# A change to a kernel

A Trainium2 kernel in raw Bass. Each change is traced through the code before it is run; then its result is given, and at the end why.

## The inputs

From the reference program:

~~~python
D_MODEL = 1024
BATCH = 1
SEQ = 512
DEPTH = 1
HEAD_DIM = 64
NSA_HEADS = 8
NSA_KV_HEADS = 2
NSA_GROUP = NSA_HEADS // NSA_KV_HEADS
SB_HEADS = 8
CMP_LEN = 32
CMP_STRIDE = 16
CMP_HIDDEN = 256
SEL_LEN = 64
SEL_TOPK = 4
WINDOW = 512
Q_BLOCK = 128
N_BUCKETS = 32
MAX_DISTANCE = 128
D_FF = 4 * D_MODEL
EPS = 1e-6
NEG = -1e30
FORCE_BONUS = 1e4
NSA_Q_W = NSA_HEADS * HEAD_DIM
NSA_KV_W = NSA_KV_HEADS * HEAD_DIM
SB_W = SB_HEADS * HEAD_DIM
SPLITS = (NSA_Q_W, 6 * NSA_KV_W, 3 * NSA_HEADS, 3 * SB_W, 2 * D_MODEL)
IN_COLS = sum(SPLITS)
kernel_name = 'hybrid_nsa_stickbreaking_block'
_drawn_inputs = setup_inputs
def setup_inputs(seed: int = 0) -> dict:
    key = jax.random.key(seed)
    ks = jax.random.split(key, 20)
    def nrm(k, shape, scale):
        return jax.random.normal(k, shape, jnp.float32) * scale
    flat_in = CMP_LEN * HEAD_DIM
    return {
        'x': nrm(ks[0], (BATCH, SEQ, D_MODEL), 1.0),
        'norm_attn': 1.0 + nrm(ks[1], (DEPTH, D_MODEL), 0.1),
        'w_in': nrm(ks[2], (DEPTH, D_MODEL, IN_COLS), D_MODEL ** -0.5),
        'rel_bias': nrm(ks[3], (N_BUCKETS, NSA_HEADS), 0.5),
        'cmp_k_pe': nrm(ks[4], (DEPTH, CMP_LEN, HEAD_DIM), 0.1),
        'cmp_k_w1': nrm(ks[5], (DEPTH, flat_in, CMP_HIDDEN), flat_in ** -0.5),
        'cmp_k_b1': nrm(ks[6], (DEPTH, CMP_HIDDEN), 0.02),
        'cmp_k_w2': nrm(ks[7], (DEPTH, CMP_HIDDEN, HEAD_DIM), CMP_HIDDEN ** -0.5),
        'cmp_v_pe': nrm(ks[8], (DEPTH, CMP_LEN, HEAD_DIM), 0.1),
        'cmp_v_w1': nrm(ks[9], (DEPTH, flat_in, CMP_HIDDEN), flat_in ** -0.5),
        'cmp_v_b1': nrm(ks[10], (DEPTH, CMP_HIDDEN), 0.02),
        'cmp_v_w2': nrm(ks[11], (DEPTH, CMP_HIDDEN, HEAD_DIM), CMP_HIDDEN ** -0.5),
        'w_up_nsa': nrm(ks[12], (DEPTH, NSA_Q_W, D_MODEL), NSA_Q_W ** -0.5),
        'w_up_sb': nrm(ks[13], (DEPTH, SB_W, D_MODEL), SB_W ** -0.5),
        'w_out': nrm(ks[14], (DEPTH, D_MODEL, D_MODEL), D_MODEL ** -0.5),
        'norm_mlp': 1.0 + nrm(ks[15], (DEPTH, D_MODEL), 0.1),
        'w_ff1': nrm(ks[16], (DEPTH, D_MODEL, D_FF), D_MODEL ** -0.5),
        'w_ff2': nrm(ks[17], (DEPTH, D_FF, D_MODEL), D_FF ** -0.5),
        'norm_final': 1.0 + nrm(ks[18], (D_MODEL,), 0.1),
    }
def setup_inputs(seed=0):
    import zlib
    import numpy as np
    out = dict(_drawn_inputs(seed))
    spreads = {}
    factors = {'cmp_k_pe': 24.838, 'cmp_k_b1': 64.0, 'cmp_v_pe': 3.828, 'cmp_v_b1': 8.0}
    for name, (base, spread) in spreads.items():
        noise = np.random.default_rng([zlib.crc32(name.encode()), seed]).standard_normal(out[name].shape)
        drawn = base * np.exp(spread * noise) if base else spread * noise
        out[name] = __import__('jax').numpy.asarray(drawn.astype(out[name].dtype))
    for name, factor in factors.items():
        out[name] = (out[name] * factor).astype(out[name].dtype)
    return out
~~~

## The kernel

This version passes the check below. Parts that the changes do not touch are left out, as marked.

~~~python
import math
from contextlib import ExitStack
import numpy as np
import concourse.bass as bass
from concourse import mybir
F32 = mybir.dt.float32
F32R = mybir.dt.float32r
BF16 = mybir.dt.bfloat16
U32 = mybir.dt.uint32
ALU = mybir.AluOpType
ACT = mybir.ActivationFunctionType
AX = mybir.AxisListType
P = 128
T = 512
D = 1024
KT = D // P
RT = T // P
# ... lines 18 to 20 left out
HG = H // G
PAIRS = 4
# ... lines 23 to 25 left out
CI = CL * DH // P
NB = T // 64
TOPK = 4
BUCKETS = 32
FT = 4 * D // P
# ... lines 31 to 36 stand in the diff
FORCE = 1e4
P_CK, P_CV, P_V, P_KS, P_KW, P_QN = 0, 1, 2, 4, 5, 6
P_SV, P_SQK, P_GM = 10, 14, 22
# ... lines 40 to 48 stand in the diff
GM_SB = 4
UNITS = PAIRS * 2 * G * RT
SB_BEFORE = [24, 8] + [12] * 6
SB_BEHIND = [12, 4] + [0] * 6
NS_AHEAD = 8
NS_LAST = 9
NS_PRODUCTS = [0, 0, 24 - NS_AHEAD] + [2, 4, 3, 4, 4, 4, 3, 4] * 7 + [2, 4, 3, 4, 4] + [8, 6, 4, 0, 0]
# ... lines 56 to 63 left out
def bank_plan():
    order = [(("pan", 0), 0), (("pan", 1), 1), (("v", 0), 2), (("v", 1), 3), ("rms", 6), ("vec0", 7), (("v", 2), 4),
# ... lines 66 to 79 left out
    order += [(("osb", p), 6) for p in range(PAIRS)]
    order += [(("gm", i), 6 if i > GM_SB and i % 2 == 0 else 7) for i in range(16)]
    order += [(("s", u), u % 3) for u in range(UNITS)]
    order += [(("t", u), 3 + u % 2) for u in range(UNITS)]
    order += [(("ons", p), 5) for p in range(PAIRS)]
    for n in range(KT):
# ... lines 86 to 93 stand in the diff
    for name, b in order:
        assert name not in use, name
        use[name] = (b, seen.get(b, 0))
        seen[b] = seen.get(b, 0) + 1
    return use
USE = bank_plan()
GATE_STEPS = gate_steps()
def panel_product(p):
    if P_V <= p < P_V + 2:
        return "v", RT - 1
    if P_SV <= p < P_SV + RING:
        return "pan", p - RING
    if p < P_GM:
        return "pan", p
    if p < P_UP:
        return "gm", p - P_GM
    if p < P_OUT:
# ... lines 111 to 128 stand in the diff
    return p, bg // G, bg % G, r, run
def block_kernel(nc, xT, panels, w_gn, norms, rel_bias, pe, w1, b1, w2, onehot, cst, outT):
    with ExitStack() as ctx:
        top = [nc.sbuf_base + (-nc.sbuf_base) % 64]
        fence = ctx.enter_context(nc.sbuf_tensor("arena", [P, (nc.sbuf_usable_end - top[0] - 256) // 4], F32))
        limit = nc.sbuf_usable_end
        def place(name, shape, dt=F32, at=None):
            size = int(np.prod(shape[1:])) * (2 if dt == BF16 else 4)
            size += (-size) % 64
            start = top[0] if at is None else at
            if at is None:
                top[0] += size
            assert start + size <= limit, (name, start + size - limit)
            return nc.alloc_sbuf_tensor_at(name, shape, dt, offset=start)
        def sem(name):
            return ctx.enter_context(nc.semaphore(name))
        whi = place("whi", [P, RING, 8, P], F32R)
        at_wlo = top[0]
        wlo = place("wlo", [P, RING, 8, P], F32R)
        wraw = [place(f"wraw{i}", [P, 8, P], at=at_wlo + 4096 * i) for i in range(RING)]
        rstd_b = place("rstd_b", [P, T])
        tmp_at = top[0]
        tmp = place("tmp", [P, 2, T])
        ones = place("ones", [P, P])
        nrm = place("nrm", [P, 3, KT])
        epsc = place("epsc", [P, 1])
        onec = place("onec", [P, 1])
        after_kept = top[0]
# ... lines 157 to 162 left out
        at_sbq = top[0]
# ... lines 164 to 167 left out
        at_sbv = top[0]
# ... lines 169 to 247 left out
        def with_suffix(name, at, at_sx):
            n = (at_sx - at) // 4
            t = place(name, [P, n + P], F32R, at=at)
            first = t[:, 2 * T:2 * T + P]
# ... lines 252 to 261 left out
        def probs_tile(run, r):
# ... lines 263 to 265 left out
            last = t[:, RT, P * r:P * r + P]
            return bass.AP(last.tensor, last.offset, [list(last.ap[0]), [-(T + P), r + 1], [1, P]])
        gm2 = place("gm2", [P, 16 - GM_IN_ATT, T], at=at_g)
        mx = [place(f"mx{i}", [P, T], at=at_sbk + 16384 + 2048 * i) for i in range(4)]
        x_res = place("x_res", [P, KT, T], at=at_sbk)
        h2h = place("h2h", [P, KT, T], F32R, at=at_q)
# ... lines 272 to 277 stand in the diff
        full = [sem(f"bank{i}_full") for i in range(8)]
        free = [sem(f"bank{i}_free") for i in range(8)]
        def where(name):
            return name if isinstance(name, list) else USE[name]
        def claim(eng, name):
            b, n = where(name)
            if not (isinstance(n, int) and n == 0):
                eng.wait_ge(free[b], n)
            return bank[b]
        def filled(ins, name):
            ins.then_inc(full[where(name)[0]], 1)
        def result(eng, name):
            b, n = where(name)
            eng.wait_ge(full[b], n + 1)
            return bank[b]
        def emptied(ins, name):
            ins.then_inc(free[where(name)[0]], 1)
        def stored(eng, name):
            b, n = where(name)
            eng.wait_ge(free[b], n + 1)
        x_in = [sem(f"x_in{i}") for i in range(KT)]
        small_in, table_in, cst_in, gn_in, cmp_in = sem("norms_in"), sem("bias_table_in"), sem("constants_in"), sem("gate_weights_in"), sem("cmp_weights_in")
        vec_out, dt_in, x2_in = sem("bias_out"), sem("bias_rows_in"), [sem("cmp_k_tokens_in"), sem("cmp_v_tokens_in")]
        hank_in, xres_in, out_sem = [sem(f"bias_in{i}") for i in range(PAIRS)], sem("residual_in"), sem("out_written")
        w_in = [sem(f"panel_in{i}") for i in range(RING)]
        sv_in = [sem(f"stick_value_panel_in{c}") for c in range(RING)]
        w_hi, w_lo, w_used = sem("panel_hi"), sem("panel_lo"), sem("panel_low_half_used")
        zero_done = sem("zero_halves")
        first_in, first_hi, first_lo = sem("first_half_panel_in"), sem("first_half_panel_hi"), sem("first_half_panel_lo")
        set_done, cast_done = sem("memsets"), sem("const_casts")
        h_hi, h_lo, sq_done, sqs_done = sem("h_hi"), sem("h_lo"), sem("sq_done"), sem("sqsum_done")
        rst, gn_split, gate_st = sem("rstd_ready"), sem("gate_weights_split"), sem("branch_gate_steps")
        t_in, t_hi = sem("scaled_in_bank"), sem("scaled_hi")
        bm_done, hid_act, kc_cp, kc_split = sem("block_matrices"), sem("hidden_gelu"), sem("kc_copied"), sem("kc_split")
        c_bias, c_min, c_sub, c_exp, c_pready, c_link = sem("cmp_bias"), sem("cmp_min"), sem("cmp_less_min"), sem("cmp_exp"), sem("cmp_probs"), sem("cmp_links")
        q_twice, k_twice = sem("stick_queries_twice"), sem("keys_twice")
        zc, ze, zl, zs = sem("z_clamped"), sem("z_exp"), sem("z_log"), sem("softplus")
        zh, zlo, c_acc = sem("softplus_hi"), sem("softplus_lo"), sem("stick_sums")
        o_hi, qm_done = sem("mixer_out_hi"), sem("masked_queries")
# ... lines 317 to 329 stand in the diff
        def stick_pv_done(eng, h):
            result(eng, ("osb", h // 2))
        def sparse_pv_done(eng, run):
            p, br = divmod(run // 2, 2)
            if br:
                result(eng, ("ons", p))
            else:
                eng.wait_ge(s_pv, p + 1)
        def token_pairs(eng, i):
            stored(eng, ("pan", i))
            for g in range(G):
                src = ckv[64 * g:64 * g + 64, i, :]
                eng.dma_start(x2[i][0:64, g, :], src).then_inc(x2_in[i], 16)
                eng.dma_start(x2[i][64:128, g, 0:T - 1], src[:, 1:T]).then_inc(x2_in[i], 16)
        def output(eng, t, n):
            eng.wait_ge(y_fin, KT * t + n + 1)
            eng.dma_start(outT[:, n, HALF[t]], x_res[:, n, HALF[t]]).then_inc(out_sem, 16)
        block = ctx.enter_context(nc.Block())
        @block.sync
        def _(sp):
            def panel(p, i=0):
                if p >= RING:
                    sp.wait_ge(w_used, p - RING + 1 + RING * i)
                sp.dma_start(wraw[p % RING][:], panels[p + RING * i].rearrange("p (k m) -> p k m", k=8)).then_inc(w_in[p % RING], 16)
            def panel_loop(first, last):
                rounds = (last - first) // RING
                with sp.Fori(0, rounds) as i:
                    for j in range(RING):
                        panel(first + j, i)
                for p in range(first + RING * rounds, last):
                    panel(p)
# ... lines 361 to 386 left out
            sp.dma_start(cstb[:], cst[:, 0:2 * P + 2 * T]).then_inc(cst_in, 16)
            sp.dma_start(tables[:], cst[:, 3 * P + 2 * T:]).then_inc(cst_in, 16)
# ... lines 389 to 392 left out
            for c in range(RING):
                sp.dma_start(svraw[c][:], panels[P_SV + c].rearrange("p (k m) -> p k m", k=8)).then_inc(sv_in[c], 16)
            for p in range(P_SQK, P_SQK + RING):
                sp.wait_ge(w_used, p - 2 * RING + 1)
                sp.dma_start(wraw[p % RING][:], panels[p].rearrange("p (k m) -> p k m", k=8)).then_inc(w_in[p % RING], 16)
            panel_loop(P_SQK + RING, P_GM + GM_SB + 4)
            for q in range(PAIRS):
                if q == 2:
                    panel(P_GM + GM_SB + 4)
                stick_pv_done(sp, H - 1 if q >= 2 else H - 3)
                sp.dma_start(hank[:, q], bass.AP(vf.tensor, 3 * P + 2 * T * q, [[1, P], [HG * 2 * T, G], [1, T]])).then_inc(hank_in[q], 16)
            panel_loop(P_GM + GM_SB + 5, P_UP + RING)
            sparse_pv_done(sp, 4 * PAIRS - 1)
# ... lines 406 to 412 stand in the diff
            sp.wait_ge(out_sem, 16 * 2 * KT)
# ... lines 414 to 420 stand in the diff
                ins.then_inc(w_lo, 1)
            for got, done, half in ((first_hi, first_lo, slice(0, 4)), (w_hi, w_lo, slice(4, 8))):
                pool.wait_ge(got, 1)
                nc.gpsimd.tensor_tensor(wlo[:, 0, half], wraw[0][:, half], whi[:, 0, half].bitcast(F32), ALU.subtract).then_inc(done, 1)
            for p in range(RING, P_SV):
                low(p)
            for c in range(RING):
                pool.wait_ge(w_hi, P_SV + c + 1)
# ... lines 429 to 439 stand in the diff
            A = nc.scalar.activation
            def exp_and_ln():
                nc.scalar.preload_act_table_set("natural_log_exp_and_others")
            exp_and_ln()
            act.dma_start(nrm[:], norms).then_inc(small_in, 16)
# ... lines 445 to 454 stand in the diff
                if half == 0:
                    act.wait_ge(w_in[s], landed(p))
                    result(act, panel_product(p - RING))
# ... lines 458 to 469 stand in the diff
            act.wait_ge(small_in, 16)
            for k in range(KT):
                if k == 3:
                    first_half(1, w_in[0], w_hi)
# ... lines 474 to 476 left out
                A(hh[:, k], xs[:, k], ACT.Copy, scale=nrm[:, 0, k:k + 1]).then_inc(h_hi, 1)
                if k == 0:
                    first_half(0, first_in, first_hi)
            for c in range(2):
                act.wait_ge(w_in[P_V + c], 16)
                A(vw_h[:, :, P * c:P * c + P], wraw[P_V + c][:], ACT.Copy).then_inc(w_hi, 1)
            act.wait_ge(gn_in, 16)
            A(vw_h[:, :, 2 * P:VW], gns[:], ACT.Copy).then_inc(gn_split, 1)
            for k in range(KT):
                if k >= 2:
                    act.wait_ge(sqs_done, k - 1)
                A(sqt[:, k % 2], xs[:, k], ACT.Square).then_inc(sq_done, 1)
# ... lines 489 to 588 left out
            for i in range(UNITS + 5):
# ... lines 590 to 608 left out
                if i >= 16 and i % 16 == 4:
                    p = i // 16 - 1
                    A(qn[0][:, p], result(act, ("ons", p))[:], ACT.Copy).then_inc(o_hi, 1)
# ... lines 612 to 618 left out
            for n in range(KT):
                act.wait_ge(mxs, n + 1)
                A(hh[:, n], mx[2 * (n % 2)][:], ACT.Copy).then_inc(m_hi, 1)
                split(P_UP + n + RING)
            for n in range(KT):
                stored(act, ("out", n))
                A(h2h[:, n], x_res[:, n], ACT.Copy, scale=nrm[:, 1, n:n + 1]).then_inc(h2hi, 1)
# ... lines 626 to 656 stand in the diff
            for t in range(2):
                c = HALF[t]
                for n in range(4):
                    stored(act, ("end", t, n))
                    act.wait_ge(y_ss, 4 * t + n + 3)
                    A(fin_sq[:, n % 2, c], x_res[:, 4 + n, c], ACT.Square).then_inc(y_sq, 1)
                ps = result(act, ("rms3", t))
                if t == 0:
                    act.wait_ge(r_lo, FT)
                emptied(A(tmp[:, 0, c], ps[:, c], ACT.Ln, bias=epsc[:], scale=1.0 / D), ("rms3", t))
                stored(act, ("rms3", t))
                A(tmp[:, 0, c], tmp[:, 0, c], ACT.Exp, scale=-0.5).then_inc(rs3, 1)
# ... lines 669 to 671 left out
        def _(dve):
# ... lines 673 to 719 left out
            for i in range(2):
                dve.wait_ge(x2_in[i], 16 * 4)
                for g in range(G):
                    src = x2[i][:, g, :]
                    row = src.ap[0]
# ... lines 725 to 793 left out
            def cmp_probs(r):
# ... lines 795 to 807 left out
                row = c_s[:].ap[0]
# ... lines 809 to 933 left out
            for n in range(KT):
# ... lines 935 to 944 left out
                V.tensor_tensor(a[:], a[:], b[:], ALU.add).then_inc(mxs, 1)
                dve.wait_ge(m_hi, n + 1)
                V.tensor_tensor(hl[:, n], a[:], hh[:, n].bitcast(F32), ALU.subtract).then_inc(m_lo, 1)
            dve.wait_ge(xres_in, 16 * RING)
            def add_sq(n, sq, acc, got, done):
# ... lines 950 to 952 left out
                else:
                    dve.wait_ge(done, n)
                    V.tensor_tensor(acc, acc, sq, ALU.add).then_inc(done, 1)
            for n in range(KT):
                ps = result(dve, ("out", n))
                ins = V.tensor_tensor(x_res[:, n], ps[:], x_res[:, n], ALU.add)
                emptied(ins, ("out", n))
                dve.wait_ge(h2hi, n + 1)
# ... lines 961 to 993 stand in the diff
                dve.wait_ge(rs3, t + 1)
                for n in range(KT):
                    V.scalar_tensor_tensor(out=x_res[:, n, c], in0=x_res[:, n, c], scalar=nrm[:, 2, n:n + 1], in1=tmp[:, 0, c],
                                           op0=ALU.mult, op1=ALU.mult).then_inc(y_fin, 1)
# ... lines 998 to 1001 left out
                    emptied(V.tensor_tensor(x_res[:, 4 + n, c], ps[:, c], x_res[:, 4 + n, c], ALU.add), ("end", t, n))
# ... lines 1003 to 1008 left out
        def _(pe_):
            M = nc.tensor.matmul
            def three(out, lh, ll, rh, rl, start, stop, **kw):
                M(out, ll, rh, start=start, stop=False, **kw)
# ... lines 1013 to 1019 stand in the diff
                        k, a = divmod(m, 3)
                    else:
                        a, k = divmod(m, KT)
                    if m == 0:
                        claim(pe_, name)
                    if m == 0 and p == 0:
                        pe_.wait_ge(first_lo, 1)
                    if m == (12 if p == 0 else 0):
                        pe_.wait_ge(w_lo, p + 1 + more)
                    if ready and a == 0:
# ... lines 1030 to 1036 stand in the diff
            def stick_values(r):
                pe_.wait_ge(w_lo, P_SV + RING)
                o = claim(pe_, ("sv", r))
                rows = slice(P * r, P * r + P)
                for k in range(KT):
# ... lines 1042 to 1044 left out
                    if r == RT - 1 and k >= KT - 2:
                        low.then_inc(w_used, 1)
                        mid.then_inc(w_used, 1)
# ... lines 1048 to 1052 left out
            def rounded(k):
                pe_.wait_ge([first_hi, w_hi][k // 4], 1)
# ... lines 1055 to 1195 left out
            def gate_products(first, count):
                while count:
# ... lines 1198 to 1200 left out
                    first, count = first + n, count - n
# ... lines 1202 to 1309 left out
            for i in range(0, UNITS + 5, 2):
# ... lines 1311 to 1313 left out
                products = sum(NS_PRODUCTS[i:i + 2])
# ... lines 1315 to 1324 left out
            with pe_.Fori(0, KT // RING) as i:
                for n in range(RING):
                    p = P_UP + n
                    s = p % RING
                    for m, (oh, ol) in enumerate((qn, (sq_h, sq_l))):
# ... lines 1330 to 1335 left out
                        if m == 1:
                            low.then_inc(w_used, 1)
# ... lines 1338 to 1351 left out
            for n in range(2):
                panel(P_FF + n, ("ff", 0, n), h2h, h2l, 21, 24, tilewise=True)
            b = claim(pe_, "rms2")
            pe_.wait_ge(x_ss, KT)
# ... lines 1356 to 1380 stand in the diff
            pe_.wait_ge(y_sq, 12)
            filled(M(bank[USE[("rms3", 1)][0]][:, HALF[1]], ones[:], fin_sq[:, 1, HALF[1]], start=False, stop=True), ("rms3", 1))
def bucket(n):
    exact = BUCKETS // 2
# ... lines 1385 to 1387 left out
def constants():
# ... lines 1389 to 1403 left out
    for r in range(2):
        own = (P * (r + 2) + np.arange(P)) // 64
        n = np.arange(NB)[None, :]
        add = np.where((n == own[:, None]) | (n == 0), FORCE, np.where(n <= own[:, None], 0.0, -FORCE))
# ... lines 1408 to 1411 left out
def kernel(**inputs):
# ... lines 1413 to 1415 left out
    w_in = a["w_in"][0]
    order = np.concatenate([np.arange(64) + 64 * h for j in range(PAIRS) for h in (j, j + HG)])
    kv = 512
    def cols(m):
# ... lines 1420 to 1427 left out
    ff1 = cols(a["w_ff1"][0])
    ff2 = [cols(a["w_ff2"][0][D * q:D * q + D]) for q in range(QF)]
    parts = [cols(kvc(0)), cols(kvc(1)), cols(kvc(3)), cols(kvc(5)), cols(kvc(2)), cols(kvc(4)),
             cols(w_in[:, 0:512][:, order]), cols(sb[:, 1024:1536])]
# ... lines 1432 to 1439 stand in the diff
    norms = np.stack([a["norm_attn"][0], a["norm_mlp"][0], a["norm_final"]]).reshape(3, KT, P).transpose(2, 0, 1)
    two = ("cmp_k", "cmp_v")
    pe = np.stack([a[c + "_pe"][0].reshape(CI, P) for c in two]).transpose(2, 0, 1)
    w1 = np.stack([a[c + "_w1"][0].reshape(CI, P, CM).transpose(1, 0, 2) for c in two])
# ... lines 1444 to 1451 left out
    args = [nc.dram_tensor(k, v.shape, mybir.dt.from_np(v.dtype), kind="ExternalInput").ap() for k, v in arrays.items()]
    args.append(nc.dram_tensor("out_0_dram", (P, KT, T), F32, kind="ExternalOutput").ap())
# ... lines 1454 to 1457 left out
~~~

## The check

Each version is built for the chip and then run in the instruction-level simulator with its race detector on. The run must end, and the outputs must be finite and agree with the reference within bounds. A version can fail by a data race, a semaphore race, a deadlock, NaN or inf, wrong values, a read of memory that it has not written, or a refusal by the build. The simulator fills memory that was never written with NaN and refuses most reads of bytes that still belong to an earlier tile. The race detector takes semaphore waits and drains, with what follows from them, as order. Queue order serves between TensorE's matmuls and transposes, except in the row-tile case below; on another engine it does not order a compute instruction's write after an earlier compute instruction's read, whatever the distance. It also counts as data races, when nothing orders them, two engines on one PSUM bank and 32-partition quadrant, reads included; two matmuls from different row tiles of one tiling mode into one bank and quadrant; and two Pool instructions in which different Q7 cores both read or both write the same 16 partitions, the cores being counted from each operand's start partition. A wait on an engine's compute instruction covers its earlier compute instructions. Most reads of SBUF or PSUM bytes last written under another tensor's name are refused, padding included.

## Change 1, to the kernel above

~~~diff
--- before.py
+++ after.py
@@ -31,6 +31,7 @@
 QF = 4
 EPS = 1e-6
 ALL = slice(0, P)
+ALL_T = slice(0, T)
 GROUP = [slice(0, DH), slice(DH, P)]
 HALF = [slice(0, T // 2), slice(T // 2, T)]
 BIG = 1e30
@@ -40,9 +41,11 @@
 P_UP = P_GM + 16
 P_OUT = P_UP + 8
 P_FF = P_OUT + 8
-FF_ORDER = [(1, 0), (1, 1), (2, 0), (1, 2), (2, 1), (1, 3), (2, 2), (2, 3)]
-NPANEL = P_FF + 8 * len(FF_ORDER)
 RING = 4
+P_FF2 = P_FF + 8
+N_PLAIN = P_FF2 + 32
+N_SEVEN = 4 * 3
+NPANEL = P_FF + 64
 X_EARLY = 6
 WARM = 9
 GM_IN_ATT = 12
@@ -86,8 +89,10 @@
         order += [(("up0", n), 2 * (n % 2)), (("up1", n), 2 * (n % 2) + 1)]
     order += [(("out", n), 4 + n % 2) for n in range(KT)]
     order += [("rms2", 6)]
-    for s, (which, q) in enumerate(FF_ORDER):
-        order += [(("ff", s, n), n % 4 if which == 1 else 4 + n % 2) for n in range(8 if s < 7 else 4)]
+    order += [(("ff", 0, n), n % 4) for n in range(8)]
+    for j in range(N_SEVEN):
+        order += [(("wa", j), j % 2), (("wx", j), 2), (("wr", j), 3), (("f2", 2 * j), 4), (("f2", 2 * j + 1), 5)]
+    order += [(("f2", 24 + n), 4 + n % 2) for n in range(4)]
     order += [(("end", t, n), 4 * t + n) for t in range(2) for n in range(4)]
     order += [(("rms3", t), t) for t in range(2)]
     seen, use = {}, {}
@@ -111,18 +116,44 @@
         return "up1", p - P_UP
     if p < P_FF:
         return "out", p - P_OUT
-    return "ff", (p - P_FF) // 8, (p - P_FF) % 8
+    if p < P_FF2:
+        return "ff", 0, p - P_FF
+    return "f2", p - P_FF2
+def slot(p):
+    if p < P_FF2:
+        return p % RING
+    m = p - P_FF2
+    return m % 2 if m < 2 * N_SEVEN else (2, 0, 1, 3)[m % 4]
+def source(p):
+    if p < P_FF2:
+        return p
+    m = p - P_FF2
+    return P_FF2 + 4 * (m // 2) + 2 + m % 2 if m < 2 * N_SEVEN else P_FF2 + 2 * N_SEVEN + m
+def in_slot_ahead_of(p):
+    if p < P_FF2:
+        return panel_product(p - RING)
+    m = p - P_FF2
+    if m < 2:
+        return "ff", 0, 6 + m
+    if m < 24:
+        return "f2", m - 2
+    return (("wx", N_SEVEN - 1), ("f2", 22), ("f2", 23), ("wr", N_SEVEN - 1))[m - 24] if m < 28 else ("f2", m - 4)
+def sum_slots():
+    s = [(0, 1, 2, 3)]
+    spare = 4
+    for j in range(1, N_SEVEN):
+        s1, s2, s3, s4 = s[-1]
+        s.append((spare, s3, s2, s1))
+        spare = s4
+    return s
+S1, S2, S3, S4 = range(4)
+SUM_SLOTS = sum_slots()
+T1, T3, T2, T4 = range(4)
 def later_use(name, i):
     b, use = USE[name]
     bi, per_i = USE[name[:-1] + (name[-1] + RING,)]
     assert b == bi
     return [b, use + (per_i - use) * i]
-def ff_use(stage, n, q, i):
-    b, use = USE[("ff", stage, n)]
-    bq, per_q = USE[("ff", stage + 2, n)]
-    bi, per_i = USE[("ff", stage, n + RING)]
-    assert b == bq == bi
-    return [b, use + (per_q - use) * q + (per_i - use) * i]
 def unit(u):
     run, r = divmod(u, RT)
     p, bg = divmod(run, 2 * G)
@@ -272,6 +303,24 @@
         h2l = place("h2l", [P, KT, T], F32R, at=at_q + 16384)
         r_h = place("r_h", [P, 2 * 8, T], F32R, at=at_sbv)
         r_l = place("r_l", [P, 2 * 8, T], F32R, at=at_sbv + 32768)
+        h2raw = place("h2raw", [P, KT, T], at=at_sbv + 49152)
+        th = place("th", [P, 4, 4, T // 2], F32R, at=after_kept)
+        tl = place("tl", [P, 4, 4, T // 2], F32R, at=after_kept + 16384)
+        sh = place("sh", [P, 4, 4, P], F32R, at=at_sbq + 4096)
+        land = place("land", [P, 8, P], at=at_sbq + 12288)
+        sl = place("sl", [P, 4, 4, P], F32R, at=at_sbv + 65536)
+        tr = place("tr", [P, 4, 4, T // 2], at=after_kept + 16384)
+        sr = place("sr", [P, 4, 4, P], at=at_sbv + 65536)
+        u2s = place("u2s", [P, T // 2], at=at_sbv + 73728)
+        def sum_hi(j, i):
+            c = SUM_SLOTS[j][i]
+            return sh[:, c] if c < 4 else whi[:, 3, 0:4]
+        def sum_raw(j, i):
+            c = SUM_SLOTS[j][i]
+            return sr[:, c] if c < 4 else wraw[3][:, 0:4]
+        def sum_lo(j, i):
+            c = SUM_SLOTS[j][i]
+            return sl[:, c] if c < 4 else wlo[:, 3, 0:4]
         fin_sq = place("fin_sq", [P, 2, T], at=after_kept)
         fin_ss = place("fin_ss", [P, T], at=after_kept + 4096)
         bank = [ctx.enter_context(nc.psum_tensor(f"bank{i}", [P, T], F32)) for i in range(8)]
@@ -317,13 +366,26 @@
         s_exp, s_rec, s_nrm, s_pv = sem("scores_exp"), sem("sum_reciprocal"), sem("probs_ready"), sem("sparse_pv")
         sig_done, mxs, m_hi, m_lo = sem("gates"), sem("mixed"), sem("mixed_hi"), sem("mixed_lo")
         x_sq, x_ss, h2hi, h2lo, rs2 = sem("x_squared"), sem("x_sqsum"), sem("h2_hi"), sem("h2_lo"), sem("rstd2_ready")
-        r_pos, r_sc, r_hi, r_lo = sem("relu"), sem("relu_squared"), sem("r_hi"), sem("r_lo")
+        r_sq, r_hi, r_lo = sem("relu_squared"), sem("r_hi"), sem("r_lo")
+        raw_h2, hx_raw, hx_hi, hx_lo = sem("h2_raw"), sem("h2_sums"), sem("h2_sums_hi"), sem("h2_sums_lo")
+        s_raw, s_hi, s_lo = sem("weight_sums"), sem("weight_sums_hi"), sem("weight_sums_lo")
+        pa_hi, pa_lo, pd_hi, pd_lo = sem("pair_first_hi"), sem("pair_first_lo"), sem("pair_second_hi"), sem("pair_second_lo")
+        s3_used, u2_ready, u2_copied, v_ready = sem("third_sum_used"), sem("u2_in_bank"), sem("u2_copied"), sem("v_in_bank")
+        c11_made, c22_made, pos2 = sem("c11_made"), sem("c22_made"), sem("second_tile_relu")
+        m7_copied = sem("m7_copied")
         y_sq, y_ss, rs3, y_fin = sem("y_squared"), sem("y_sqsum"), sem("rstd3_ready"), sem("y_final")
         vf = nc.dram_tensor("bias_by_distance", [H, 2 * T], F32, kind="Internal").ap()
         def qm_steps(p):
             return 6 + (4 if p else 0) + 2 * p
         def landed(p):
-            return 16 * (p // RING + (1 if p < P_SV else 0))
+            if p < P_FF2:
+                return 16 * (p // RING + (1 if p < P_SV else 0))
+            m = p - P_FF2
+            if m < 2 * N_SEVEN:
+                return 16 * (source(p) // RING)
+            return 16 * ((P_FF2 + 4 * N_SEVEN + 4 * ((m - 24) // 4) + (0, 2, 3, 1)[m % 4]) // RING)
+        def landed_pair(j, o):
+            return 16 * ((P_FF2 + 4 * j + o) // RING)
         def gate_tile(i):
             return gm[:, i, :] if i < GM_IN_ATT else gm2[:, i - GM_IN_ATT, :]
         SB_A = [(0, 0, T), (1, T, 2 * T), (2, 2 * T, SBW)]
@@ -406,7 +468,32 @@
             for n in range(RING):
                 sp.dma_start(x_res[:, 2 * n:2 * n + 2], xT[2 * n:2 * n + 2].rearrange("k p t -> p k t")).then_inc(xres_in, 16)
                 panel(P_UP + RING + n)
-            panel_loop(P_UP + 2 * RING, NPANEL)
+            panel_loop(P_UP + 2 * RING, P_FF2)
+            def late_panel(p):
+                sp.dma_start(wraw[slot(p)][:], panels[source(p)].rearrange("p (k m) -> p k m", k=8)).then_inc(w_in[slot(p)], 16)
+            def pair_panel(j, o, dst):
+                sp.dma_start(dst[:], panels[P_FF2 + 4 * j + o].rearrange("p (k m) -> p k m", k=8)).then_inc(w_in[2 + o], 16)
+            for j in range(N_SEVEN):
+                if j == 0:
+                    sp.wait_ge(w_used, P_FF + 5)
+                else:
+                    result(sp, ("wx", j - 1))
+                pair_panel(j, 0, wraw[2])
+                if j:
+                    sp.wait_ge(pd_lo, j)
+                pair_panel(j, 1, land)
+                for o in range(2):
+                    sp.wait_ge(w_used, P_FF2 + 2 * j - 2 + o + 1)
+                    late_panel(P_FF2 + 2 * j + o)
+            for n in range(8):
+                m = 2 * N_SEVEN + n
+                if n == 0:
+                    result(sp, ("wx", N_SEVEN - 1))
+                elif n == 3:
+                    result(sp, ("wr", N_SEVEN - 1))
+                else:
+                    sp.wait_ge(w_used, P_FF2 + (m - 3 if n < 3 else m - 4) + 1)
+                late_panel(P_FF2 + m)
             for t in range(2):
                 for n in range(0, KT, t + 1):
                     output(sp, t, n)
@@ -414,7 +501,7 @@
         @block.gpsimd
         def _(pool):
             def low(p, i=0):
-                s = p % RING
+                s = slot(p)
                 pool.wait_ge(w_hi, p + 1 + RING * i)
                 for k in range(0, KT, 2):
                     ins = nc.gpsimd.tensor_tensor(wlo[:, s, k:k + 2], wraw[s][:, k:k + 2], whi[:, s, k:k + 2].bitcast(F32), ALU.subtract)
@@ -429,11 +516,11 @@
                 for k in range(0, KT, 2):
                     ins = nc.gpsimd.tensor_tensor(svw_l[:, c, k:k + 2], svraw[c][:, k:k + 2], svw_h[:, c, k:k + 2].bitcast(F32), ALU.subtract)
                 ins.then_inc(w_lo, 1)
-            rounds = (NPANEL - P_SQK) // RING
+            rounds = (P_FF2 - P_SQK) // RING
             with pool.Fori(0, rounds) as i:
                 for p in range(P_SQK, P_SQK + RING):
                     low(p, i)
-            for p in range(P_SQK + RING * rounds, NPANEL):
+            for p in range(P_SQK + RING * rounds, N_PLAIN):
                 low(p)
         @block.scalar
         def _(act):
@@ -445,10 +532,10 @@
             for k in (1, 2, 4, 6):
                 act.dma_start(xs[:, k, :], xT[k]).then_inc(x_in[k], 16)
             def split(p):
-                s = p % RING
+                s = slot(p)
                 act.wait_ge(w_in[s], landed(p))
                 if p >= RING:
-                    result(act, panel_product(p - RING))
+                    result(act, in_slot_ahead_of(p))
                 A(whi[:, s], wraw[s][:], ACT.Copy).then_inc(w_hi, 1)
             def split_half(p, half):
                 s = p % RING
@@ -458,12 +545,6 @@
                 ins = A(whi[:, s, 4 * half:4 * half + 4], wraw[s][:, 4 * half:4 * half + 4], ACT.Copy)
                 if half == 1:
                     ins.then_inc(w_hi, 1)
-            def split_next(stage, n, q, i):
-                p = P_FF + 8 * stage + n + RING
-                s = p % RING
-                act.wait_ge(w_in[s], landed(p) + 16 * (4 * q + i))
-                result(act, ff_use(stage, n, q, i))
-                A(whi[:, s], wraw[s][:], ACT.Copy).then_inc(w_hi, 1)
             def first_half(i, landed, done):
                 act.wait_ge(landed, 16)
                 A(whi[:, 0, 4 * i:4 * i + 4], wraw[0][:, 4 * i:4 * i + 4], ACT.Copy).then_inc(done, 1)
@@ -626,31 +707,75 @@
                 if n >= 2:
                     act.wait_ge(x_ss, n - 1)
                 A(tmp[:, n % 2], x_res[:, n], ACT.Square).then_inc(x_sq, 1)
+                A(h2raw[:, n], x_res[:, n], ACT.Copy, scale=nrm[:, 1, n:n + 1]).then_inc(raw_h2, 1)
                 split(P_OUT + n + RING)
+            for i in range(4):
+                act.wait_ge(hx_raw, i + 1)
+                A(th[:, i], tr[:, i], ACT.Copy).then_inc(hx_hi, 1)
             ps = result(act, "rms2")
             emptied(A(rstd_b[:], ps[:], ACT.Ln, bias=epsc[:], scale=1.0 / D), "rms2")
             stored(act, "rms2")
-            A(rstd_b[:], rstd_b[:], ACT.Exp, scale=-1.0).then_inc(rs2, 1)
-            def hidden_high(n, nr, row):
-                act.wait_ge(r_sc, nr + 1)
-                A(r_h[:, row], tmp[:, n % 2], ACT.Copy).then_inc(r_hi, 1)
+            A(rstd_b[:], rstd_b[:], ACT.Exp, scale=-0.5).then_inc(rs2, 1)
+            def hidden_high(nr):
+                q, n = divmod(nr, 8)
+                t = tmp[:, n % 2]
+                A(r_h[:, q % 2 * 8 + n], t, ACT.Square).then_inc(r_hi, 1)
+                A(t, t, ACT.Square).then_inc(r_sq, 1)
+            def pair_first_high(j):
+                act.wait_ge(w_in[2], landed_pair(j, 0))
+                result(act, ("wx", j - 1) if j else ("ff", 0, 4))
+                A(whi[:, 2], wraw[2][:], ACT.Copy).then_inc(pa_hi, 1)
+            def pair_second_high(j):
+                act.wait_ge(w_in[3], landed_pair(j, 1))
+                result(act, ("wr", j - 1) if j else ("ff", 0, 5))
+                A(whi[:, 3, 4:8], land[:, 4:8], ACT.Copy).then_inc(pd_hi, 1)
+            def sum_high(j, i):
+                act.wait_ge(s_raw, 4 * j + i + 1)
+                A(sum_hi(j, i), sum_raw(j, i), ACT.Copy).then_inc(s_hi, 1)
             for n in range(8):
-                split(P_FF + n + RING)
-                hidden_high(n, n, n)
-            with act.Fori(0, QF - 1) as q:
-                b, use = USE[("ff", 2, 7)]
-                uses = USE[("ff", 4, 7)][1] - use
-                act.wait_ge(full[b], use - uses + 1 + uses * q)
-                with act.Fori(0, 2) as i:
-                    for n in range(RING):
-                        split_next(1, n, q, i)
-                        hidden_high(n, 8 + n + 8 * q + RING * i, (q + 1) % 2 * 8 + n + RING * i)
-                with act.Fori(0, 2) as i:
-                    for n in range(RING):
-                        split_next(2, n, q, i)
+                if n < 4:
+                    split(P_FF + n + RING)
+                stored(act, ("ff", 0, n))
+                hidden_high(n)
+                if n == 4:
+                    pair_first_high(0)
+                if n == 5:
+                    for i in range(4):
+                        sum_high(0, i)
+                if n >= 6:
+                    split(P_FF2 + n - 6)
+            for j in range(N_SEVEN):
+                if j:
+                    stored(act, ("wa", j - 1))
+                    hidden_high(8 + 2 * j - 2)
+                pair_second_high(j)
+                if j:
+                    act.wait_ge(pos2, j)
+                    hidden_high(8 + 2 * j - 1)
+                    stored(act, ("wr", j - 1))
+                act.wait_ge(r_lo, 8 + 2 * j - 1)
+                emptied(A(tmp[:, 0, 0:T // 2], result(act, ("wx", j))[:, 0:T // 2], ACT.Copy), ("wx", j))
+                act.wait_ge(s3_used, j + 1)
+                act.wait_ge(r_lo, 8 + 2 * j)
+                A(tmp[:, 1, T // 2:T], bank[3][:, 0:T // 2], ACT.Copy).then_inc(m7_copied, 1)
+                if j + 1 < N_SEVEN:
+                    pair_first_high(j + 1)
+                act.wait_ge(u2_ready, j + 1)
+                A(u2s[:], bank[j % 2][:, 0:T // 2], ACT.Copy).then_inc(u2_copied, 1)
+                split(P_FF2 + 2 * j + 2)
+                if j + 1 < N_SEVEN:
+                    for i in range(4):
+                        sum_high(j + 1, i)
+                split(P_FF2 + 2 * j + 3)
+            stored(act, ("wa", N_SEVEN - 1))
+            hidden_high(8 * QF - 2)
+            act.wait_ge(pos2, N_SEVEN)
+            hidden_high(8 * QF - 1)
+            split(P_FF2 + 26)
+            split(P_FF2 + 27)
             for n in range(4):
-                split(P_FF + 8 * 7 + n + RING)
-                stored(act, ("ff", 7, n))
+                split(P_FF2 + 28 + n)
+                stored(act, ("f2", 24 + n))
                 if n >= 2:
                     act.wait_ge(y_ss, n - 1)
                 A(fin_sq[:, n % 2], x_res[:, n], ACT.Square).then_inc(y_sq, 1)
@@ -961,33 +1086,122 @@
                 V.scalar_tensor_tensor(out=h2l[:, n], in0=x_res[:, n], scalar=nrm[:, 1, n:n + 1], in1=h2h[:, n].bitcast(F32),
                                        op0=ALU.mult, op1=ALU.subtract).then_inc(h2lo, 1)
                 add_sq(n, tmp[:, n % 2], mx[0][:], x_sq, x_ss)
+            near, far = slice(0, T // 2), slice(T // 2, T)
+            dve.wait_ge(raw_h2, KT)
+            V.tensor_tensor(tr[:, T1], h2raw[:, 0:4, far], h2raw[:, 0:4, near], ALU.subtract).then_inc(hx_raw, 1)
+            V.tensor_tensor(tr[:, T3], h2raw[:, 4:8, far], h2raw[:, 0:4, far], ALU.subtract).then_inc(hx_raw, 1)
+            dve.wait_ge(hx_raw, 1)
+            V.tensor_tensor(tr[:, T2], h2raw[:, 4:8, far], tr[:, T1], ALU.subtract).then_inc(hx_raw, 1)
+            dve.wait_ge(hx_raw, 3)
+            V.tensor_tensor(tr[:, T4], h2raw[:, 4:8, near], tr[:, T2], ALU.subtract).then_inc(hx_raw, 1)
+            for i in range(4):
+                if i == 2:
+                    dve.wait_ge(hx_raw, 4)
+                dve.wait_ge(hx_hi, i + 1)
+                V.tensor_tensor(tl[:, i], tr[:, i], th[:, i].bitcast(F32), ALU.subtract).then_inc(hx_lo, 1)
             dve.wait_ge(rs2, 1)
-            def hidden_tile(name, n, nr, row, peeled=False):
-                t = tmp[:, n % 2]
-                ps = result(dve, name)
-                if not (peeled and n < 2):
-                    dve.wait_ge(r_lo, nr - 1)
-                V.tensor_scalar(t, ps[:], 0.0, None, ALU.max).then_inc(r_pos, 1)
-                dve.wait_ge(r_pos, nr + 1)
-                emptied(V.tensor_tensor(t, ps[:], t, ALU.mult), name)
-                stored(dve, name)
-                V.tensor_tensor(t, t, rstd_b[:], ALU.mult).then_inc(r_sc, 1)
-                dve.wait_ge(r_hi, nr + 1)
-                V.tensor_tensor(r_l[:, row], t, r_h[:, row].bitcast(F32), ALU.subtract).then_inc(r_lo, 1)
+            def positive(out, src, cols):
+                return V.scalar_tensor_tensor(out=out, in0=src, scalar=0.0, in1=rstd_b[:, cols], op0=ALU.max, op1=ALU.mult)
+            def hidden_low(nr):
+                q, n = divmod(nr, 8)
+                row = q % 2 * 8 + n
+                dve.wait_ge(r_sq, nr + 1)
+                V.tensor_tensor(r_l[:, row], tmp[:, n % 2], r_h[:, row].bitcast(F32), ALU.subtract).then_inc(r_lo, 1)
             def add_product(name, n):
                 ps = result(dve, name)
                 emptied(V.tensor_tensor(x_res[:, n], ps[:], x_res[:, n], ALU.add), name)
+            def first_sums(j):
+                dve.wait_ge(w_in[3], landed_pair(j, 1))
+                V.tensor_tensor(sum_raw(j, S1), land[:, 0:4], land[:, 4:8], ALU.add).then_inc(s_raw, 1)
+                dve.wait_ge(w_in[2], landed_pair(j, 0))
+                if j:
+                    dve.wait_ge(s3_used, j)
+                dve.wait_ge(s_raw, 4 * j + 1)
+                V.tensor_tensor(sum_raw(j, S2), sum_raw(j, S1), wraw[2][:, 0:4], ALU.subtract).then_inc(s_raw, 1)
+            def third_sum(j):
+                if j:
+                    dve.wait_ge(u2_ready, j)
+                V.tensor_tensor(sum_raw(j, S3), wraw[2][:, 0:4], land[:, 0:4], ALU.subtract).then_inc(s_raw, 1)
+            def fourth_sum(j):
+                if j:
+                    dve.wait_ge(v_ready, j)
+                dve.wait_ge(s_raw, 4 * j + 2)
+                V.tensor_tensor(sum_raw(j, S4), wraw[2][:, 4:8], sum_raw(j, S2), ALU.subtract).then_inc(s_raw, 1)
+            def sum_low(j, i):
+                dve.wait_ge(s_raw, 4 * j + 4)
+                dve.wait_ge(s_hi, 4 * j + i + 1)
+                V.tensor_tensor(sum_lo(j, i), sum_raw(j, i), sum_hi(j, i).bitcast(F32), ALU.subtract).then_inc(s_lo, 1)
+            def pair_first_low(j, half):
+                dve.wait_ge(s_raw, 4 * j + 3 + half)
+                dve.wait_ge(pa_hi, j + 1)
+                k = slice(4 * half, 4 * half + 4)
+                V.tensor_tensor(wlo[:, 2, k], wraw[2][:, k], whi[:, 2, k].bitcast(F32), ALU.subtract).then_inc(pa_lo, 1)
+            def pair_second_low(j):
+                dve.wait_ge(s_raw, 4 * j + 3)
+                dve.wait_ge(pd_hi, j + 1)
+                V.tensor_tensor(wlo[:, 3, 4:8], land[:, 4:8], whi[:, 3, 4:8].bitcast(F32), ALU.subtract).then_inc(pd_lo, 1)
+            def c11(j):
+                stored(dve, ("wx", j))
+                V.tensor_tensor(tmp[:, 0, near], bank[j % 2][:, near], tmp[:, 0, near], ALU.add).then_inc(c11_made, 1)
+                dve.wait_ge(c11_made, j + 1)
+                positive(tmp[:, 0, near], tmp[:, 0, near], near)
+            def c22(j):
+                dve.wait_ge(v_ready, j + 1)
+                dve.wait_ge(m7_copied, j + 1)
+                V.tensor_tensor(tmp[:, 1, far], bank[j % 2][:, near], tmp[:, 1, far], ALU.add).then_inc(c22_made, 1)
+            def c12(j):
+                a = result(dve, ("wa", j))
+                emptied(positive(tmp[:, 0, far], a[:, near], far), ("wa", j))
+            def c21(j):
+                r = result(dve, ("wr", j))
+                dve.wait_ge(u2_copied, j + 1)
+                emptied(V.tensor_tensor(tmp[:, 1, near], r[:, near], u2s[:], ALU.add), ("wr", j))
+                stored(dve, ("wr", j))
+                dve.wait_ge(c22_made, j + 1)
+                positive(tmp[:, 1], tmp[:, 1], ALL_T).then_inc(pos2, 1)
             for n in range(8):
-                hidden_tile(("ff", 0, n), n, n, n, peeled=True)
-            with dve.Fori(0, QF - 1) as q:
-                with dve.Fori(0, 2) as i:
-                    for n in range(RING):
-                        hidden_tile(ff_use(1, n, q, i), n, 8 + n + 8 * q + RING * i, (q + 1) % 2 * 8 + n + RING * i)
-                with dve.Fori(0, 2) as i:
-                    for n in range(RING):
-                        add_product(ff_use(2, n, q, i), n + RING * i)
+                ps = result(dve, ("ff", 0, n))
+                if n >= 2:
+                    dve.wait_ge(r_lo, n - 1)
+                emptied(positive(tmp[:, n % 2], ps[:], ALL_T), ("ff", 0, n))
+                hidden_low(n)
+                if n == 5:
+                    first_sums(0)
+                    third_sum(0)
+                    fourth_sum(0)
+                if n == 6:
+                    pair_first_low(0, 0)
+                    pair_first_low(0, 1)
+                    sum_low(0, S3)
+            for j in range(N_SEVEN):
+                if j:
+                    c12(j - 1)
+                    c21(j - 1)
+                    hidden_low(8 + 2 * j - 2)
+                sum_low(j, S2)
+                if j:
+                    hidden_low(8 + 2 * j - 1)
+                pair_second_low(j)
+                c11(j)
+                sum_low(j, S1)
+                sum_low(j, S4)
+                add_product(("f2", 2 * j), 2 * j % 8)
+                if j + 1 < N_SEVEN:
+                    first_sums(j + 1)
+                    third_sum(j + 1)
+                    pair_first_low(j + 1, 0)
+                c22(j)
+                if j + 1 < N_SEVEN:
+                    fourth_sum(j + 1)
+                    pair_first_low(j + 1, 1)
+                    sum_low(j + 1, S3)
+                add_product(("f2", 2 * j + 1), (2 * j + 1) % 8)
+            c12(N_SEVEN - 1)
+            c21(N_SEVEN - 1)
+            hidden_low(8 * QF - 2)
+            hidden_low(8 * QF - 1)
             for n in range(4):
-                add_product(("ff", 7, n), n)
+                add_product(("f2", 24 + n), n)
                 add_sq(n, fin_sq[:, n % 2], fin_ss[:], y_sq, y_ss)
             def final_norm(t):
                 c = HALF[t]
@@ -1013,7 +1227,7 @@
                 M(out, lh, rl, start=False, stop=False, **kw)
                 return M(out, lh, rh, start=False, stop=stop, **kw)
             def panel(p, name, xh, xl, first=0, last=24, ready=None, more=0, row=0, cols=slice(0, T), tilewise=False):
-                s = p % RING
+                s = slot(p)
                 b = bank[where(name)[0]]
                 for m in range(first, last):
                     if ready or tilewise:
@@ -1030,7 +1244,7 @@
                         pe_.wait_ge(ready, k + 1)
                     lhs = (wlo if a == 0 else whi)[:, s, k, :]
                     ins = M(b[:, cols], lhs, (xl if a == 1 else xh)[:, row + k, cols], start=(m == 0), stop=(m == 23))
-                    if a == 0 and k == KT - 1 and p < NPANEL - 4:
+                    if a == 0 and k == KT - 1 and p < N_PLAIN - 4:
                         ins.then_inc(w_used, 1)
                     if m == 23:
                         filled(ins, name)
@@ -1356,25 +1570,76 @@
             filled(M(b[:], ones[:], mx[0][:], start=True, stop=True), "rms2")
             for n in range(2, 8):
                 panel(P_FF + n, ("ff", 0, n), h2h, h2l)
-            with pe_.Fori(0, QF - 1) as q:
-                with pe_.Fori(0, 2) as i:
-                    for n in range(RING):
-                        panel(P_FF + 8 + n, ff_use(1, n, q, i), h2h, h2l, more=16 * q + RING * i)
-                with pe_.Fori(0, 2) as i:
-                    for n in range(RING):
-                        if n == 0:
-                            pe_.wait_ge(r_lo, 8 * q + 8)
-                        panel(P_FF + 16 + n, ff_use(2, n, q, i), r_h, r_l, more=16 * q + RING * i, row=q % 2 * 8)
-            pe_.wait_ge(r_lo, 8 * QF)
-            for n in range(4):
-                panel(P_FF + 56 + n, ("ff", 7, n), r_h, r_l, row=(QF - 1) % 2 * 8)
+            def products(o, wh, wl, xh, xl, start, stop):
+                for k in range(4):
+                    M(o, wl[:, k], xh[:, k], start=(start and k == 0), stop=False, skip_group_check=True)
+                for k in range(4):
+                    M(o, wh[:, k], xl[:, k], start=False, stop=False, skip_group_check=True)
+                for k in range(4):
+                    ins = M(o, wh[:, k], xh[:, k], start=False, stop=(stop and k == 3), skip_group_check=True)
+                return ins
+            def by_weight():
+                return [(a, k) for a in range(3) for k in range(KT)]
+            def last_rows_last():
+                return [(a, k) for a in range(3) for k in range(6)] + [(a, k) for k in (6, 7) for a in (0, 2, 1)]
+            def second_product(m, order, first=0, last=24):
+                p, name = P_FF2 + m, ("f2", m)
+                s, q = slot(p), m // 8
+                b = bank[where(name)[0]]
+                for i in range(first, last):
+                    a, k = order[i]
+                    if i == 0:
+                        claim(pe_, name)
+                        pe_.wait_ge(w_lo, p + 1)
+                    if m % 8 == 0 and k >= 6:
+                        if a == 1:
+                            pe_.wait_ge(r_lo, 8 * q + k + 1)
+                        else:
+                            pe_.wait_ge(r_hi, 8 * q + k + 1)
+                    elif i == 0 and m % 8 == 0:
+                        pe_.wait_ge(r_lo, 8 * q + 6)
+                    ins = M(b[:], (wlo if a == 0 else whi)[:, s, k, :], (r_l if a == 1 else r_h)[:, q % 2 * 8 + k], start=(i == 0), stop=(i == 23))
+                    if a == 0 and k == KT - 1:
+                        ins.then_inc(w_used, 1)
+                    if i == 23:
+                        filled(ins, name)
+            near, far = slice(0, T // 2), slice(T // 2, T)
+            pe_.wait_ge(hx_lo, 4)
+            for j in range(N_SEVEN):
+                a = claim(pe_, ("wa", j))[:, near]
+                pe_.wait_ge(pa_lo, 2 * j + 1)
+                products(a, whi[:, 2, 0:4], wlo[:, 2, 0:4], h2h[:, 0:4, near], h2l[:, 0:4, near], True, False)
+                x = claim(pe_, ("wx", j))[:, near]
+                pe_.wait_ge(pa_lo, 2 * j + 2)
+                filled(products(x, whi[:, 2, 4:8], wlo[:, 2, 4:8], h2h[:, 4:8, near], h2l[:, 4:8, near], True, True), ("wx", j))
+                r = claim(pe_, ("wr", j))[:, near]
+                pe_.wait_ge(s_lo, 4 * j + 1)
+                products(r, sum_hi(j, S3), sum_lo(j, S3), th[:, T3], tl[:, T3], True, False).then_inc(s3_used, 1)
+                second_product(2 * j, by_weight())
+                pe_.wait_ge(c11_made, j + 1)
+                pe_.wait_ge(s_lo, 4 * j + 2)
+                products(a, sum_hi(j, S2), sum_lo(j, S2), th[:, T2], tl[:, T2], False, False).then_inc(u2_ready, 1)
+                second_product(2 * j + 1, by_weight(), 0, 12)
+                pe_.wait_ge(u2_copied, j + 1)
+                pe_.wait_ge(s_lo, 4 * j + 3)
+                products(a, sum_hi(j, S1), sum_lo(j, S1), th[:, T1], tl[:, T1], False, False).then_inc(v_ready, 1)
+                second_product(2 * j + 1, by_weight(), 12, 24)
+                pe_.wait_ge(c22_made, j + 1)
+                pe_.wait_ge(s_lo, 4 * j + 4)
+                filled(products(a, sum_hi(j, S4), sum_lo(j, S4), h2h[:, 4:8, far], h2l[:, 4:8, far], False, True), ("wa", j))
+                pe_.wait_ge(m7_copied, j + 1)
+                pe_.wait_ge(pd_lo, j + 1)
+                filled(products(r, whi[:, 3, 4:8], wlo[:, 3, 4:8], th[:, T4], tl[:, T4], False, True), ("wr", j))
+            second_product(24, last_rows_last())
+            for m in range(25, 28):
+                second_product(m, by_weight())
             def total(t):
                 b = claim(pe_, ("rms3", t))
                 pe_.wait_ge(y_ss, 8 + 3 * t)
                 return M(b[:, HALF[t]], ones[:], fin_ss[:, HALF[t]], start=True, stop=(t == 0))
             for t in range(2):
                 for n in range(4):
-                    panel(NPANEL - 4 + n, ("end", t, n), r_h, r_l, row=(QF - 1) % 2 * 8, cols=HALF[t])
+                    panel(N_PLAIN - 4 + n, ("end", t, n), r_h, r_l, row=(QF - 1) % 2 * 8, cols=HALF[t])
                     if t == 1 and n == 0:
                         filled(total(0), ("rms3", 0))
             total(1)
@@ -1432,8 +1697,11 @@
     for p in range(PAIRS):
         parts += [cols(sb[:, P * p:P * p + P]), cols(sb[:, 512 + P * p:512 + P * p + P])]
     parts += [cols(gates), up, cols(a["w_out"][0])]
-    for which, q in FF_ORDER:
-        parts.append(ff1[8 * q:8 * q + 8] if which == 1 else ff2[q])
+    parts.append(ff1[0:8])
+    for j in range(N_SEVEN):
+        q, i = divmod(j, 4)
+        parts += [ff1[8 + 2 * j:10 + 2 * j], ff2[q][2 * i:2 * i + 2]]
+    parts.append(ff2[QF - 1])
     panels = np.concatenate(parts)
     assert panels.shape == (NPANEL, P, KT * P), panels.shape
     w_gn = w_in[:, 1280:1304].reshape(KT, P, 24).transpose(1, 0, 2)
~~~

### Trace

1. The diff, in order.
 - Constants: `ALL_T`, `P_FF2`, `N_PLAIN`, `N_SEVEN = 12`; `FF_ORDER` goes.
 - `bank_plan`: names `wa` (banks 0/1), `wx` (2), `wr` (3), `f2` (4/5).
 - Helpers: `slot`, `source`, `in_slot_ahead_of`, `sum_slots`; `ff_use` goes.
 - SBUF: `h2raw`, `th`, `tl`/`tr` (same bytes), `sh`, `land`, `sl`/`sr` (same bytes), `u2s`.
 - Semaphores: `r_pos` and `r_sc` go; `r_sq`, the sum and pair semaphores, `c11_made`, `c22_made`, `pos2` and `m7_copied` arrive; `landed` is rewritten.
 - SP: pair and late panel loads. Pool: `low` by slot, up to `N_PLAIN`.
 - ACT: `h2raw` and `th` copies, `rstd_b` exponent -0.5, a new `hidden_high`, pair and sum roundings, bank copies.
 - DVE: T sums, S sums, low halves, the four C blocks. PE: seven products per pair, with `f2` products between.
 - Host: panels in the new order.

2. Is the arithmetic right? `wraw[2]` holds A11 and A12, and `land` holds A21 and A22. The sums are S1=A21+A22, S2=S1-A11, S3=A11-A21, S4=A12-S2. T1=B12-B11, T3=B22-B12, T2=B22-T1, and T4=B21-T2 with its sign turned. Bank `wa` becomes M1, then M1+M6 (u2), then adds M5 (V), then S4·B22: this is C12. `wr` holds M7, then adds A22·T4; with u2 it is C21. V+M7 is C22 and M1+`wx` is C11. All four match the seven-product form. relu(x)·rstd squared equals relu(x)²·rstd², so the exponent -0.5 fits.

3. Do the panel counts agree? P_GM=22, P_UP=38, P_OUT=46, P_FF=54, P_FF2=62. The last plain panels are P_FF+4 in slot 2, +5 in slot 3, +6 in slot 0 and +7 in slot 1, as `in_slot_ahead_of` and the pair functions assume. `w_in[2]` has 15 indices 2..58 less the skipped stick round: 14·16=224. The pair load makes it 240, and `landed_pair(0,0)` = 16·(62//4) = 240. `w_in[3]` reaches 240 for `land` likewise. For m=0 `source` is 64, giving 256; slot 0 had 15 landings and its sixteenth gives 256. These agree.

4. Do the sum slots get reused too soon? Pair 0 uses (0,1,2,3), pair 1 (4,2,1,0), pair 2 (3,1,2,4). S2 of pair 1 takes slot 2, S3's old place, after `s3_used`≥1. S3 takes slot 1 after `u2_ready`≥1, and S4 takes slot 0 after `v_ready`≥1. At pair 2, S1 takes slot 3, which held S4 of pair 0, read by the finished `wa` product that `c12(0)` waited for. At j=11 the same waits hold with 11. `sum_lo` overwrites `sr` only after `s_raw`≥4j+4 and `s_hi`≥4j+i+1, so every reader of the raw sum is done. This closes.

5. `tl` over `tr`: T2 reads `tr[:, T1]`. The DVE waits `hx_raw`≥3 before T4, which covers that read before `tl[:, 0]` is written. T4 reads `tr[:, T2]`, closed by `hx_raw`≥4 at i=2. The ACT reads close on `hx_hi`. `wlo[:, 2]` over `wraw[2]` waits `s_raw` 4j+3 for the first half and 4j+4 for the second, plus `pa_hi`. These are ordered.

6. `h2raw` occupies bytes 49152..65535 from `at_sbv`, the same as `r_l` rows 8..15. Row 8 is first written at nr=8, long after `hx_raw`≥4. The earlier owners of these areas stand in left-out lines, so no finding rests on them.

7. Does pair 0 progress? SP waits `w_used`≥59, loads the pair, then m=0 at `w_used`≥61. DVE makes the sums at n=5 and ACT rounds them at n=5. PE needs `pa_lo` 1 and 2 and `s_lo` 1, all posted at DVE n=6. ACT copies `wx` after `r_lo`≥7, then copies M7 after `r_lo`≥8. `c11` follows, then `u2_ready`, `u2_copied`, `v_ready`, `c22_made`. `s_lo` counts S3, S2, S1, S4, the order in which PE consumes them. No cycle appears. At j=11 the guarded parts for j+1 are skipped, and panels 24..27 go to slots 2,0,1,3 behind `wx` 11, `f2` 22, `f2` 23 and `wr` 11.

8. The new `hidden_high`, on ACT:
 `A(r_h[:, q % 2 * 8 + n], t, ACT.Square).then_inc(r_hi, 1)`
 `A(t, t, ACT.Square).then_inc(r_sq, 1)`
 with `t = tmp[:, n % 2]`. For nr=0 the first reads all 2 KiB per partition of `tmp[:, 0]`, written by DVE's `positive` and ordered by `stored(act, ("ff", 0, 0))`. The second writes those same bytes. Does anything order this write after the first one's read? Between the lines there is no wait: `r_hi` is incremented by the first, but ACT does not wait on it. The only waiters on `r_hi` in the printed lines are on PE, in `second_product`.

9. Could queue order serve? The check's race rule accepts it only between TensorE instructions, and states that elsewhere it does not order a write after an earlier read, at any distance. The Trainium skill's VectorE page says that a semaphore removes a stale same-engine read-after-write, and that it measured stale read-after-write on ScalarE too. Could another engine supply the order? DVE waits for `r_sq`, which comes after both instructions, and nothing returns to ACT between them. For nr=0 the pair is open; nr=14 and nr=31 run the same two lines.

10. Is this the kernel's usual shape? Elsewhere an in-place step that follows a read is guarded: Ln is followed by `stored(act, "rms2")` before Exp, and `c11` waits `c11_made` before `positive`. The second Square's own read of `t` is part of the same instruction and is no issue; the earlier Square's read is the open one.

11. Remaining `tmp` accesses: `hidden_low` waits `r_sq`, and ACT's M2 and M7 copies wait `r_lo`. `c22` waits `v_ready` and `m7_copied`, and `c21` waits `c22_made`. The final `fin_sq` over `th` follows `stored` of `f2` 24, which PE filled after the last `th` product. These close.

12. Weighing: counts, slots, algebra and progress hold in the printed lines. The unordered write after read on `tmp` exists from the first hidden tile on every schedule, and repeats for all 32 tiles. Values would probably still be right, as both instructions stream the same bytes in step. The forecast is that the race detector reports ACT's in-place Square against the Square just ahead of it.

Verdict before the run: it fails with a data race (chance of passing: 7 in 100).

### Result

The version failed with a semaphore race.

~~~text
SemaphoreRace: SP (I-408) increments semaphore 142:panel_in3 from 224 to 240 and is not ordered after Activation (I-1748)'s wait for it >= 224, which can be met by SP (I-385) (incremented it to 224) and also by this update: on hardware the wait may pass after either.
~~~

## Trying a fix

Semaphore 142, panel_in3, is `w_in[3]`. ACT's wait for 224 is `split(P_FF + 5)`: panel 59, `landed` = 16·(59//4) = 224. SP's step from 224 to 240 is the new `pair_panel(0, 1, land)`. For j=0 SP waits only `w_used` ≥ P_FF+5 = 59, which proves panel 58 in slot 2 used; `if j:` skips the wait ahead of `land`. So `land` follows neither panel 59's arrival nor ACT's wait. Step 3 compared counts, not this order. `w_used` ≥ P_FF+6 = 60 supplies it: PE used panel 59 after Pool's low half, after ACT's split. Later pairs have `pd_lo`; slots 0 to 2 follow their last users. Apart from this message, by the stated rule step 8's in-place Square still needs an order such as `r_hi` ≥ nr+1, so that wait is added too.

~~~diff
--- before.py
+++ after.py
@@ -482,4 +482,6 @@
                 if j:
                     sp.wait_ge(pd_lo, j)
+                else:
+                    sp.wait_ge(w_used, P_FF + 6)
                 pair_panel(j, 1, land)
                 for o in range(2):
@@ -721,4 +723,5 @@
                 t = tmp[:, n % 2]
                 A(r_h[:, q % 2 * 8 + n], t, ACT.Square).then_inc(r_hi, 1)
+                act.wait_ge(r_hi, nr + 1)
                 A(t, t, ACT.Square).then_inc(r_sq, 1)
             def pair_first_high(j):
~~~

The step to 240 now follows ACT's wait through `w_hi`, `w_lo` and `w_used`. PE uses panel 59 without needing `land`, so no cycle arises, and SP's next wait is for 61. `r_hi` rises once per nr in ACT order, so the second wait is met by the Square ahead of it. The remaining risk is a further fault hidden by the first, above all in areas such as `h2raw` and `land` whose earlier owners stand in left-out lines. Chance of passing: 72 in 100.

The patched version passed the check.

The pass confirms that 60 cures the semaphore race: `land` is now issued only after ACT's wait for panel 59. That a count of 60 stands for panel 59 rests on one step of `w_used` per panel, some of them made in left-out lines; the older loads in `panel` count the same way. It gives up the overlap of that load with the rest of panel 58's products and with panel 59's low products, for pair 0 only. The `r_hi` wait was not run without the other hunk, and the failing run named neither Square, though ACT had issued both Squares of nr=0 ahead of its wait for panel 59, so "still needs" rests on the stated rule alone and that run speaks against it. The patched version was not run on a chip.

## Why change 1 failed

The deciding rule, of which the message names the first half: an increment that can also meet a wait must be ordered after that wait, or after the increments that the wait counted. Before the change, `panel` waited for `w_used` of the panel RING earlier, the last user of the same slot and semaphore.

A chip could be harmed. The Trainium skill's DMA page says that two DMAs in flight on one semaphore can fill each other's count, so ACT could round `wraw[3]` before all of it has landed.

The trace in hindsight. Step 3 closed too early. It checked that "`w_in[3]` reaches 240 for `land` likewise", assuming that a correct final count makes a wait sound. Step 7 quoted "SP waits `w_used`≥59, loads the pair" and looked only for a cycle.

Steps 8 to 10 and 12 forecast a race between the two Squares in `hidden_high`. The failing run reported something else, although ACT's wait for panel 59, which the message shows already issued, stands behind both Squares of `hidden_high(0)`: that pair had been issued with no wait between them and no report, so the forecast of a report from the first hidden tile was wrong. Step 9 leaned partly on a skill page whose measurements are stale reads after a write, not a write after a read. Step 10's comparisons, Ln then Exp and `c11`, guard reads of a result just written, so they do not show that the kernel guards a write after a read alone.

To carry over. When an increment is added to a semaphore that is also waited on for a lower count, check that each such wait, or the increments it counts, is ordered before the added increment; a matching total does not show it.
